# A change to a kernel

A Trainium2 kernel in raw Bass for eight cores. Each change is traced through the code before it is run; then its result is given, and at the end why.

## The inputs

From the reference program:

~~~python
D_MODEL = 1024
BATCH = 8
SEQ = 4096
DEPTH = 1
DEC_BATCH = 2
DEC_SEQ = 16384
PAST_LEN = 128
ATTN_WIDTH = D_MODEL // 2
CONV_WIDTH = D_MODEL - ATTN_WIDTH
HEAD_DIM = 64
N_ATTN_HEADS = ATTN_WIDTH // HEAD_DIM
ATTN_CONFIGS = ((128, 1), (512, 4), (2048, 16))
BLK = 64
CONV_K = 3
D_FF = ((int(math.ceil(8 * D_MODEL / 3)) + 255) // 256) * 256
IN_WIDTH = 3 * ATTN_WIDTH + 3 * CONV_WIDTH
ALPHA = (2.0 * DEPTH) ** 0.25
BETA = (8.0 * DEPTH) ** -0.25
LN_EPS = 1e-5
NEG = -1e30
kernel_name = "hymba_dilated_attn_shortconv_deepnorm_encoder"
def setup_inputs(seed: int = 0) -> dict:
    key = jax.random.key(seed)
    ks = jax.random.split(key, 16)
    f32 = jnp.float32
    nrm = lambda k, s: jax.random.normal(k, s, dtype=f32)
    return {
        "x_prompt": nrm(ks[0], (BATCH, SEQ, D_MODEL)),
        "x_sample": nrm(ks[1], (DEC_BATCH, DEC_SEQ, D_MODEL)),
        "w_in": nrm(ks[2], (D_MODEL, IN_WIDTH)) * D_MODEL ** -0.5,
        "conv_w": nrm(ks[3], (CONV_K, CONV_WIDTH)) * CONV_K ** -0.5,
        "g_attn": 1.0 + 0.02 * nrm(ks[4], (ATTN_WIDTH,)),
        "g_conv": 1.0 + 0.02 * nrm(ks[5], (CONV_WIDTH,)),
        "w_o": nrm(ks[6], (D_MODEL, D_MODEL)) * (D_MODEL ** -0.5) * BETA,
        "ln1_g": 1.0 + 0.02 * nrm(ks[7], (D_MODEL,)),
        "ln1_b": 0.02 * nrm(ks[8], (D_MODEL,)),
        "w_gate": nrm(ks[9], (D_MODEL, D_FF)) * D_MODEL ** -0.5,
        "w_up": nrm(ks[10], (D_MODEL, D_FF)) * D_MODEL ** -0.5,
        "w_down": nrm(ks[11], (D_FF, D_MODEL)) * (D_FF ** -0.5) * BETA,
        "ln2_g": 1.0 + 0.02 * nrm(ks[12], (D_MODEL,)),
        "ln2_b": 0.02 * nrm(ks[13], (D_MODEL,)),
    }
~~~

## The kernel

This version passes the check below. Parts that the changes do not touch are left out, as marked.

~~~python
import math
from contextlib import ExitStack
import numpy as np
import concourse.bass as bass
import concourse.mybir as mybir
from concourse.bass_utils import run_bass_kernel_spmd
F32 = mybir.dt.float32
BF16 = mybir.dt.bfloat16
ALU = mybir.AluOpType
AF = mybir.ActivationFunctionType
D = 1024
DFF = 2816
NF = DFF // 128
NOWN = 8192
WIN = 6144
HALO = 1024
ALPHA = 2.0 ** 0.25
LN_EPS = 1e-5
NEGB = -30000.0
NMB = 117
CFG = (1, 4, 16)
class _Op:
    __slots__ = ("eng", "fn", "deps", "signal", "ordinal", "dma_key", "dma_ord")
    def __init__(self, eng, fn):
        self.eng = eng
        self.fn = fn
        self.deps = []
        self.signal = False
        self.ordinal = 0
        self.dma_key = None
        self.dma_ord = 0
class Prog:
    ENGS = ("tensor", "vector", "scalar", "gpsimd", "sync")
    def __init__(self, nc, es, dma_keys):
# ... lines 35 to 39 left out
        self.esem = {e: es.enter_context(nc.semaphore("pe_" + e)) for e in self.ENGS}
        self.dsem = {k: es.enter_context(nc.semaphore("dq_%d" % i)) for i, k in enumerate(dma_keys)}
# ... lines 42 to 46 left out
        self.nops = 0
    def op(self, eng, fn, reads=(), writes=(), dma=None):
        o = _Op(eng, fn)
        deps = []
        for r in reads:
            w = self.last_w.get(r)
            if w is not None:
                deps.append(w)
        for wk in writes:
            w = self.last_w.get(wk)
            if w is not None:
                deps.append(w)
            deps.extend(self.readers.get(wk, ()))
        if self.barrier_deps[eng]:
            deps.extend(self.barrier_deps[eng])
            self.barrier_deps[eng] = []
        seen = set()
        for d in deps:
            if id(d) in seen:
                continue
            seen.add(id(d))
            if d.dma_key is None and d.eng == "tensor" and eng == "tensor" and dma is None:
                continue
            o.deps.append(d)
            d.signal = True
        if dma is not None:
            o.dma_key = dma
            self.dma_counts[dma] += 1
            o.dma_ord = self.dma_counts[dma]
            o.signal = True
            self.last_dma[dma] = o
        self.pending[eng].append(o)
        self.last_op[eng] = o
        for r in reads:
            self.readers.setdefault(r, []).append(o)
        for wk in writes:
            self.last_w[wk] = o
            self.readers[wk] = []
        self.nops += 1
        return o
    def flush(self, final=False):
# ... lines 88 to 102 left out
        def run(en, eng):
# ... lines 104 to 124 left out
            if final:
                for k, n in self.dma_counts.items():
                    if n and waited.get(("d", k), 0) < 16 * n and en in ("sync",):
                        eng.wait_ge(dsem[k], 16 * n)
        with nc.Block() as block:
            @block.tensor
            def _(e):
                run("tensor", e)
            @block.vector
            def _(e):
                run("vector", e)
            @block.scalar
            def _(e):
                run("scalar", e)
            @block.gpsimd
            def _(e):
                run("gpsimd", e)
            @block.sync
            def _(e):
                run("sync", e)
# ... lines 145 to 148 left out
        for e in self.ENGS:
            self.barrier_deps[e] = list(bar)
def sl(start, n, step=1):
    return slice(start, start + (n - 1) * step + 1, step)
def build_nc(phases=("1a", "1b", "2"), dbg=False):
    SK = "ExternalOutput" if dbg else "Internal"
    nc = bass.Bass("TRN2", target_bir_lowering=False)
    dt = nc.dram_tensor
    xo = dt("xo", [NOWN, D], F32, kind="ExternalInput").ap()
    xh = dt("xh", [2 * HALO, D], F32, kind="ExternalInput").ap()
    mb_d = dt("mb", [128, 2 * NMB], F32, kind="ExternalInput").ap()
    etab_d = dt("etab", [128, 3 * 4 * 512], F32, kind="ExternalInput").ap()
    ident_d = dt("ident", [128, 128], F32, kind="ExternalInput").ap()
    w_in_d = dt("w_in", [D, 3 * D], F32, kind="ExternalInput").ap()
    w_o_d = dt("w_o", [D, D], F32, kind="ExternalInput").ap()
    w_gate_d = dt("w_gate", [D, DFF], F32, kind="ExternalInput").ap()
    w_up_d = dt("w_up", [D, DFF], F32, kind="ExternalInput").ap()
    w_down_d = dt("w_down", [DFF, D], F32, kind="ExternalInput").ap()
    cw_d = dt("cw", [128, 12], F32, kind="ExternalInput").ap()
    gcol_d = dt("gcol", [128, 8], F32, kind="ExternalInput").ap()
    lnp_d = dt("lnp", [128, 4 * D], F32, kind="ExternalInput").ap()
    lncol_d = dt("lncol", [128, 16], F32, kind="ExternalInput").ap()
    yo = dt("yo", [NOWN, D], F32, kind="ExternalOutput").ap()
    qs = dt("qs", [4, 128, NOWN], BF16, kind=SK).ap()
    ks = dt("ks", [4, 128, 2 * WIN], BF16, kind=SK).ap()
    vs = dt("vs", [4, 128, 2 * WIN], BF16, kind=SK).ap()
    ys = dt("ys", [4, 128, NOWN], BF16, kind=SK).ap()
    ats = dt("ats", [4, 128, NOWN], BF16, kind=SK).ap()
    wgu = dt("wgu", [NF, 128, 2 * 8 * 128], BF16, kind=SK).ap()
    dma_keys = (["xt%d" % i for i in range(8)] + ["st%d" % i for i in range(12)] + ["yst0", "yst1", "zero"]
                + ["c_%s" % n for n in ("mb", "et", "id", "cw", "gc", "ln", "win", "wo", "wo2", "wd", "lc")]
                + ["wgu_c%d" % i for i in range(4)]
                + ["ld_q0", "ld_q1", "ld_k0", "ld_k1", "ld_v0", "ld_v1", "at0", "at1"]
                + ["a2_0", "a2_1", "y2_0", "y2_1", "x2_0", "x2_1", "x2_2", "x2_3", "wr0", "wr1", "wr2", "wr3",
                   "o2_0", "o2_1"])
    with ExitStack() as top:
        P = Prog(nc, top, dma_keys)
        identf = top.enter_context(nc.sbuf_tensor("identf", [128, 128], F32))
        identb = top.enter_context(nc.sbuf_tensor("identb", [128, 128], BF16))
        mbt = top.enter_context(nc.sbuf_tensor("mbt", [128, 2 * NMB], F32))
        cwt = top.enter_context(nc.sbuf_tensor("cwt", [128, 12], F32))
        gct = top.enter_context(nc.sbuf_tensor("gct", [128, 8], F32))
        lnc = top.enter_context(nc.sbuf_tensor("lnc", [128, 16], F32))
        def PS(b):
            return ("ps", b)
        P.op("sync", lambda e: e.dma_start(out=identf[:], in_=ident_d), writes=["identf"], dma="c_id")
        P.op("sync", lambda e: e.dma_start(out=mbt[:], in_=mb_d), writes=["mbt"], dma="c_mb")
        P.op("sync", lambda e: e.dma_start(out=cwt[:], in_=cw_d), writes=["cwt"], dma="c_cw")
        P.op("sync", lambda e: e.dma_start(out=gct[:], in_=gcol_d), writes=["gct"], dma="c_gc")
        P.op("sync", lambda e: e.dma_start(out=lnc[:], in_=lncol_d), writes=["lnc"], dma="c_lc")
        P.op("vector", lambda e: e.tensor_copy(out=identb[:], in_=identf[:]), reads=["identf"], writes=["identb"])
        with ExitStack() as s1:
          if "1a" in phases:
            sb = lambda name, shape, dtp: s1.enter_context(nc.sbuf_tensor("a_" + name, shape, dtp))
            ps = [s1.enter_context(nc.psum_tensor("psa%d" % i, [128, 512], F32)) for i in range(8)]
            win = sb("win", [128, 8, 3 * D], BF16)
            xt = [sb("xt%d" % i, [128, D], F32) for i in range(8)]
            xT = [sb("xT%d" % i, [128, 8, 512], BF16) for i in range(2)]
            st = [sb("st%d" % i, [128, 512], BF16) for i in range(12)]
            gcs = [sb("gcs%d" % i, [128, 512], F32) for i in range(2)]
            hb = [sb("hb%d" % i, [128, 4, 514], F32) for i in range(3)]
            gbb = [sb("gbb%d" % i, [128, 4, 512], F32) for i in range(2)]
            ct = sb("ct", [128, 4, 512], F32)
            t0 = sb("t0", [128, 4, 512], F32)
            yst = [sb("yst%d" % i, [128, 4, 512], BF16) for i in range(2)]
            zt = sb("zt", [128, 1024], BF16)
            for cb in (1, 2, 0, 5, 3, 4):
                P.op("gpsimd", (lambda cb: lambda e: e.dma_start(out=win[:, :, cb * 512:(cb + 1) * 512], in_=w_in_d[:, cb * 512:(cb + 1) * 512].rearrange("(k p) n -> p k n", p=128)))(cb),
                     writes=[("win", cb), "win_ser"], dma="c_win")
            for f in range(NF if "nowgu" not in phases else 0):
                for g, wsrc in enumerate((w_gate_d, w_up_d)):
                    src = wsrc[:, f * 128:(f + 1) * 128].rearrange("(k p) n -> p k n", p=128)
                    dst = wgu[f, :, g * 1024:(g + 1) * 1024].rearrange("p (k n) -> p k n", k=8)
                    P.op("gpsimd", (lambda dst, src: lambda e: e.dma_start(out=dst, in_=src))(dst, src),
                         writes=[("wgu_all", (2 * f + g) % 4)], dma="wgu_c%d" % ((2 * f + g) % 4))
            P.op("vector", lambda e: e.memset(zt[:], 0.0), writes=["zt"])
            for hp in range(4):
                for side in (0, WIN - HALO):
                    for dst_t in (ks, vs):
                        P.op("sync", (lambda d_: lambda e: e.dma_start(out=d_, in_=zt[:]))(dst_t[hp, :, side:side + HALO]),
                             reads=["zt"], dma="zero")
            cnt = {"xt": 0, "st": 0, "tpb": 0, "pjb": 0, "gcs": 0, "yst": 0, "alt": 0}
            def evac(dst, src, psb, reads=(), writes=()):
                cnt["alt"] += 1
                if cnt["alt"] % 2:
                    P.op("scalar", lambda e: e.activation(out=dst, in_=src, func=AF.Copy), reads=reads, writes=[PS(psb)] + list(writes))
                else:
                    P.op("vector", lambda e: e.tensor_copy(out=dst, in_=src), reads=reads, writes=[PS(psb)] + list(writes))
            def conv_finalize(c, n, slot_h, slot_g):
                h = hb[slot_h]
                ysl = cnt["yst"] % 2
                cnt["yst"] += 1
                for j in range(4):
                    hk, gk = ("hb", slot_h, j), ("gbb", slot_g, j)
                    P.op("gpsimd", (lambda j: lambda e: e.tensor_scalar(out=ct[:, j, :], in0=h[:, j, 1:513], scalar1=cwt[:, 3 * j + 1:3 * j + 2], scalar2=0.0, op0=ALU.mult, op1=ALU.add))(j),
                         reads=[hk, "cwt"], writes=[("ct", j)])
                    P.op("gpsimd", (lambda j: lambda e: e.tensor_scalar(out=t0[:, j, :], in0=h[:, j, 0:512], scalar1=cwt[:, 3 * j:3 * j + 1], scalar2=0.0, op0=ALU.mult, op1=ALU.add))(j),
                         reads=[hk, ("hbg", slot_h), "cwt"], writes=[("t0", j)])
                    P.op("gpsimd", (lambda j: lambda e: e.tensor_tensor(out=ct[:, j, :], in0=ct[:, j, :], in1=t0[:, j, :], op=ALU.add))(j),
                         reads=[("t0", j)], writes=[("ct", j)])
                    P.op("gpsimd", (lambda j: lambda e: e.tensor_scalar(out=t0[:, j, :], in0=h[:, j, 2:514], scalar1=cwt[:, 3 * j + 2:3 * j + 3], scalar2=0.0, op0=ALU.mult, op1=ALU.add))(j),
                         reads=[hk, ("hbg", slot_h), "cwt"], writes=[("t0", j)])
                    P.op("gpsimd", (lambda j: lambda e: e.tensor_tensor(out=ct[:, j, :], in0=ct[:, j, :], in1=t0[:, j, :], op=ALU.add))(j),
                         reads=[("t0", j)], writes=[("ct", j)])
                    P.op("gpsimd", (lambda j: lambda e: e.tensor_tensor(out=yst[ysl][:, j, :], in0=ct[:, j, :], in1=gbb[slot_g][:, j, :], op=ALU.mult))(j),
                         reads=[("ct", j), gk], writes=[("yst", ysl)])
                g0 = c * 4096 + (n - 2) * 512
                for j in range(4):
                    P.op("sync", (lambda j: lambda e: e.dma_start(out=ys[j, :, g0:g0 + 512], in_=yst[ysl][:, j, :]))(j),
                         reads=[("yst", ysl)], dma="yst%d" % ysl)
            def tile_src(c, n):
                if 2 <= n <= 9:
                    return xo, c * 4096 + (n - 2) * 512
                if n < 2:
                    return xh, n * 512
                return xh, HALO + (n - 10) * 512
            all_tiles = []
            for c in range(2 if "notiles" not in phases else 0):
                tl = list(range(2, 10)) if c == 0 else list(range(12))
                if "fewtiles" in phases:
                    tl = tl[:2]
                if ("c0only" in phases and c == 1) or ("c1only" in phases and c == 0):
                    continue
                all_tiles += [(c, n) for n in tl]
            def xload(ti):
                if ti >= len(all_tiles):
                    return
                c_, n_ = all_tiles[ti]
                src_, r0_ = tile_src(c_, n_)
                for tt in range(4):
                    xs = (ti * 4 + tt) % 8
                    P.op("sync", (lambda xs, rr, src_: lambda e: e.dma_start(out=xt[xs][:], in_=src_[rr:rr + 128, :]))(xs, r0_ + tt * 128, src_),
                         writes=[("xt", xs)], dma="xt%d" % xs)
            xload(0)
            xload(1)
            tile_ctr = [0]
            for c in range(2 if "notiles" not in phases else 0):
                tiles = list(range(2, 10)) if c == 0 else list(range(12))
                if "fewtiles" in phases:
                    tiles = tiles[:2]
                if "c0only" in phases and c == 1:
                    continue
                if "c1only" in phases and c == 0:
                    continue
                prev_h = None
                for n in tiles:
                    own = 2 <= n <= 9
                    if own:
                        src, r0 = xo, c * 4096 + (n - 2) * 512
                    elif n < 2:
                        src, r0 = xh, n * 512
                    else:
                        src, r0 = xh, HALO + (n - 10) * 512
                    xTs = (c * 12 + n) % 2
                    ti = tile_ctr[0]
                    tile_ctr[0] += 1
                    for tt in range(4):
                        xs = (ti * 4 + tt) % 8
                        for kg in range(2):
                            b = cnt["tpb"] % 2
                            cnt["tpb"] += 1
                            for kk in range(4):
                                k = kg * 4 + kk
                                P.op("tensor", (lambda b, kk, xs, k: lambda e: e.transpose(out=ps[b][:, kk * 128:(kk + 1) * 128], in_=xt[xs][:, k * 128:(k + 1) * 128], identity=identf[:]))(b, kk, xs, k),
                                     reads=[("xt", xs), "identf"], writes=[PS(b)])
                            evac(xT[xTs][:, kg * 4:(kg + 1) * 4, tt * 128:(tt + 1) * 128],
                                 ps[b][:, :].rearrange("p (k t) -> p k t", k=4), b, writes=[("xT", xTs, tt, kg)])
                    xload(ti + 2)
                    need_uc = own or (c == 1 and n in (1, 10))
                    groups = []
                    if own:
                        groups += [("q", j) for j in range(4)]
                    groups += [("k", j) for j in range(4)] + [("v", j) for j in range(4)]
                    if need_uc:
                        hs = n % 3
                        gs = n % 2
                    for kind, j in groups:
                        col0 = {"q": 0, "k": 512, "v": 1024}[kind] + j * 128
                        b = 2 + cnt["pjb"] % 6
                        cnt["pjb"] += 1
                        for k in range(8):
                            P.op("tensor", (lambda b, k, col0, xTs: lambda e: e.matmul(ps[b][:, :], lhsT=win[:, k, col0:col0 + 128], rhs=xT[xTs][:, k, :], start=(k == 0), stop=(k == 7)))(b, k, col0, xTs),
                                 reads=[("win", col0 // 512)] + [("xT", xTs, t_, k // 4) for t_ in range(4)], writes=[PS(b)])
                        ss = cnt["st"] % 12
                        cnt["st"] += 1
                        evac(st[ss][:], ps[b][:, :], b, writes=[("st", ss)])
                        if kind == "q":
                            dst = qs[j, :, c * 4096 + (n - 2) * 512: c * 4096 + (n - 1) * 512]
                        elif kind == "k":
                            dst = ks[j, :, c * WIN + n * 512: c * WIN + (n + 1) * 512]
                        else:
                            dst = vs[j, :, c * WIN + n * 512: c * WIN + (n + 1) * 512]
                        P.op("sync", (lambda dst, ss: lambda e: e.dma_start(out=dst, in_=st[ss][:]))(dst, ss),
                             reads=[("st", ss)], dma="st%d" % ss)
                    if need_uc:
                        for j in range(4):
                            bgc = 2 + cnt["pjb"] % 6
                            cnt["pjb"] += 1
                            col0 = 2560 + j * 128
                            for k in range(8):
                                P.op("tensor", (lambda b, k, col0, xTs: lambda e: e.matmul(ps[b][:, :], lhsT=win[:, k, col0:col0 + 128], rhs=xT[xTs][:, k, :], start=(k == 0), stop=(k == 7)))(bgc, k, col0, xTs),
                                     reads=[("win", col0 // 512)] + [("xT", xTs, t_, k // 4) for t_ in range(4)], writes=[PS(bgc)])
                            gsl = cnt["gcs"] % 2
                            cnt["gcs"] += 1
                            P.op("scalar", (lambda gsl, b: lambda e: e.activation(out=gcs[gsl][:], in_=ps[b][:, :], func=AF.Copy))(gsl, bgc),
                                 writes=[PS(bgc), ("gcs", gsl)])
                            bu = 2 + cnt["pjb"] % 6
                            cnt["pjb"] += 1
                            col0 = 1536 + j * 128
                            for k in range(8):
                                P.op("tensor", (lambda b, k, col0, xTs: lambda e: e.matmul(ps[b][:, :], lhsT=win[:, k, col0:col0 + 128], rhs=xT[xTs][:, k, :], start=(k == 0), stop=(k == 7)))(bu, k, col0, xTs),
                                     reads=[("win", col0 // 512)] + [("xT", xTs, t_, k // 4) for t_ in range(4)], writes=[PS(bu)])
                            P.op("vector", (lambda hs, j, b, gsl: lambda e: e.tensor_tensor(out=hb[hs][:, j, 1:513], in0=ps[b][:, :], in1=gcs[gsl][:], op=ALU.mult))(hs, j, bu, gsl),
                                 reads=[("gcs", gsl)], writes=[PS(bu), ("hb", hs, j)])
                            if own:
                                bg = 2 + cnt["pjb"] % 6
                                cnt["pjb"] += 1
                                col0 = 2048 + j * 128
                                for k in range(8):
                                    P.op("tensor", (lambda b, k, col0, xTs: lambda e: e.matmul(ps[b][:, :], lhsT=win[:, k, col0:col0 + 128], rhs=xT[xTs][:, k, :], start=(k == 0), stop=(k == 7)))(bg, k, col0, xTs),
                                         reads=[("win", col0 // 512)] + [("xT", xTs, t_, k // 4) for t_ in range(4)], writes=[PS(bg)])
                                P.op("scalar", (lambda gs, j, b: lambda e: e.activation(out=gbb[gs][:, j, :], in_=ps[b][:, :], func=AF.Copy))(gs, j, bg),
                                     writes=[PS(bg), ("gbb", gs, j)])
                        hkeys = [("hb", hs, j) for j in range(4)]
                        if prev_h is not None and prev_h[0] == n - 1:
                            ph = prev_h[1]
                            P.op("vector", (lambda hs, ph: lambda e: e.tensor_copy(out=hb[hs][:, :, 0:1], in_=hb[ph][:, :, 512:513]))(hs, ph),
                                 reads=[("hb", ph, j) for j in range(4)], writes=[("hbg", hs)])
                            P.op("vector", (lambda hs, ph: lambda e: e.tensor_copy(out=hb[ph][:, :, 513:514], in_=hb[hs][:, :, 1:2]))(hs, ph),
                                 reads=hkeys, writes=[("hbg", ph)])
                            if 2 <= n - 1 <= 9:
                                conv_finalize(c, n - 1, ph, (n - 1) % 2)
                        else:
                            P.op("vector", (lambda hs: lambda e: e.memset(hb[hs][:, :, 0:1], 0.0))(hs), writes=[("hbg", hs)])
                        prev_h = (n, hs)
                        if c == 0 and n == 9:
                            P.op("vector", (lambda hs: lambda e: e.memset(hb[hs][:, :, 513:514], 0.0))(hs), writes=[("hbg", hs)])
                            conv_finalize(c, 9, hs, 9 % 2)
            P.flush()
        with ExitStack() as s2:
          if "1b" in phases:
            sb = lambda name, shape, dtp: s2.enter_context(nc.sbuf_tensor("b_" + name, shape, dtp))
            ps = [None] * 8
            for i in (0, 1, 4, 5, 6, 7):
                ps[i] = s2.enter_context(nc.psum_tensor("psb%d" % i, [128, 512], F32))
            psb16 = {i: s2.enter_context(nc.psum_tensor("psh%d" % i, [128, 1024], BF16)) for i in (2, 3)}
            et = sb("et", [128, 3 * 4, 2, 256], BF16)
            Qp = [sb("Qp%d" % i, [128, 2, 4096], BF16) for i in range(2)]
            Kp = [sb("Kp%d" % i, [128, WIN], BF16) for i in range(2)]
            Vp = [sb("Vp%d" % i, [128, WIN], BF16) for i in range(2)]
            acc = [sb("acc%d" % i, [128, 4096], F32) for i in range(2)]
            rec = sb("rec", [128, 1024], F32)
            At = [sb("At%d" % i, [128, 4096], BF16) for i in range(2)]
            PT = [sb("PT%d" % i, [128, 2, 256], BF16) for i in range(8)]
# ... lines 403 to 416 left out
            for c in range(1 if bsmall else 2):
                for hp in range(1 if bsmall else 4):
# ... lines 419 to 421 left out
                    for di, d in enumerate(CFG):
                        Q = 512 if d < 16 else 256
# ... lines 424 to 509 left out
            SKEW = 4
# ... lines 511 to 516 left out
        with ExitStack() as s3:
          if "2" in phases:
            sb = lambda name, shape, dtp: s3.enter_context(nc.sbuf_tensor("c_" + name, shape, dtp))
            ps = [s3.enter_context(nc.psum_tensor("psc%d" % i, [128, 512], F32)) for i in range(8)]
            wd = sb("wd", [128, NF, D], BF16)
            wo = sb("wo", [128, 8, D], BF16)
# ... lines 523 to 555 left out
            def defer(n, fn):
                deferred.append([n, fn])
            def tick():
                for it_ in deferred:
                    it_[0] -= 1
                due = [it_ for it_ in deferred if it_[0] <= 0]
                for it_ in due:
                    deferred.remove(it_)
                    it_[1]()
            def layernorm(src, dst, gi, eps, src_keys, dst_key, gb_eng, si, apply_gb=True, pre=None, post=None, delay=0):
                st_, mv_, sc_ = stats[si], mv[si], sc[si]
                kk = lambda n: (n, si)
                def stage_a():
                    if pre is not None:
                        pre()
                    for hh in range(2):
                        P.op("vector", (lambda hh: lambda e: e.bn_stats(out=st_[:, hh, :], in_=src[:, hh * 512:(hh + 1) * 512]))(hh),
                             reads=src_keys, writes=[kk("stats%d" % hh)])
                    P.op("vector", lambda e: e.bn_aggr(out=mv_[:], in_=st_[:].rearrange("p a s -> p (a s)")), reads=[kk("stats0"), kk("stats1")], writes=[kk("mv")])
                    P.op("vector", lambda e: e.tensor_scalar(out=sc_[:, 0:1], in0=mv_[:, 1:2], scalar1=eps, scalar2=None, op0=ALU.add), reads=[kk("mv")], writes=[kk("sc0")])
                def stage_b():
                    P.op("scalar", lambda e: e.activation(out=sc_[:, 1:2], in_=sc_[:, 0:1], func=AF.Sqrt), reads=[kk("sc0")], writes=[kk("sc1")])
# ... lines 578 to 595 left out
            NB = NOWN // 512 if "p2small" not in phases else 2
            x1T_keys = [("x1T", tt) for tt in range(4)]
            def front_start(tb):
                g0, bs = tb * 512, tb % 2
                for j in range(4):
                    P.op("sync", (lambda j, bs, g0: lambda e: e.dma_start(out=A2[bs][:, j, :], in_=ats[j, :, g0:g0 + 512]))(j, bs, g0), writes=[("A2", bs)], dma="a2_%d" % bs)
                    P.op("sync", (lambda j, bs, g0: lambda e: e.dma_start(out=Y2[bs][:, j, :], in_=ys[j, :, g0:g0 + 512]))(j, bs, g0), writes=[("Y2", bs)], dma="y2_%d" % bs)
                x2_load(tb, 0)
                x2_load(tb, 1)
            def front_sq(tb):
                bs = tb % 2
                P.op("scalar", (lambda bs: lambda e: e.activation(out=sq[:, 0:4, :], in_=A2[bs][:], func=AF.Square))(bs), reads=[("A2", bs)], writes=["sqA"])
                P.op("gpsimd", (lambda bs: lambda e: e.tensor_tensor(out=sq[:, 4:8, :], in0=Y2[bs][:], in1=Y2[bs][:], op=ALU.mult))(bs), reads=[("Y2", bs)], writes=["sqB"])
            def front_ssq(tb):
                for tt in range(4):
                    for ab in range(2):
                        for j in range(4):
                            P.op("tensor", (lambda tt, ab, j: lambda e: e.matmul(ps[3][:, tt * 2 + ab:tt * 2 + ab + 1], lhsT=sq[:, ab * 4 + j, tt * 128:(tt + 1) * 128], rhs=ones[:, 0:1], start=(j == 0), stop=(j == 3)))(tt, ab, j),
                                 reads=["sqA" if ab == 0 else "sqB", "ones"], writes=[PS(3)])
                P.op("vector", lambda e: e.tensor_scalar(out=rs[:], in0=ps[3][:, 0:8], scalar1=ALPHA * ALPHA / 512.0, scalar2=LN_EPS * ALPHA * ALPHA, op0=ALU.mult, op1=ALU.add), writes=[PS(3), "rs"])
                P.op("scalar", lambda e: e.activation(out=rs[:], in_=rs[:], func=AF.Sqrt), writes=["rs"])
                P.op("vector", lambda e: e.reciprocal(out=rs[:], in_=rs[:]), writes=["rs"])
            def x2_load(tb, tt):
                xs = (tb * 4 + tt) % 3
                g = tb * 512 + tt * 128
                P.op("sync", (lambda xs, g: lambda e: e.dma_start(out=x2[xs][:], in_=xo[g:g + 128, :]))(xs, g), writes=[("x2", xs)], dma="x2_%d" % xs)
# ... lines 622 to 660 left out
            def wload(gidx):
                if gidx >= NB * NF:
                    return
                ws, f = gidx % 4, gidx % NF
                P.op("sync", (lambda ws, f: lambda e: e.dma_start(out=wr[ws][:].rearrange("p g k n -> p (g k n)"), in_=wgu[f, :, :]))(ws, f), writes=[("wr", ws)], dma="wr%d" % ws)
# ... lines 666 to 696 left out
            def down_ln(tb, tt):
                g = tb * 512 + tt * 128
                os_ = cnt["ob"] % 2
                cnt["ob"] += 1
                def store():
                    P.op("sync", (lambda os_, g: lambda e: e.dma_start(out=yo[g:g + 128, :], in_=ob[os_][:]))(os_, g), reads=[("ob", os_)], dma="o2_%d" % os_)
                layernorm(zb2[:], ob[os_][:], 2, LN_EPS, [("zb2", 0), ("zb2", 1)], ("ob", os_), "gpsimd", 1, post=store, delay=0)
# ... lines 704 to 729 left out
        P.flush(final=True)
    return nc
def _etab():
    slopes = np.array([2.0 ** (-8.0 * (h + 1) / 8) for h in range(8)], dtype=np.float64)
    a = np.arange(128)[:, None]
    b = np.arange(256)[None, :]
    band = ((b - a) >= 0) & ((b - a) <= 128)
    dist = np.abs(b - a - 64).astype(np.float64)
    out = np.zeros((128, 3, 4, 2, 256), dtype=np.float32)
    for di, d in enumerate(CFG):
        for hp in range(4):
            for h2 in range(2):
                out[:, di, hp, h2, :] = np.where(band, np.exp(-slopes[2 * hp + h2] * d * dist), 0.0)
    return np.ascontiguousarray(out.reshape(128, -1))
def _maskbias(valid):
    mb = np.zeros((128, 2 * NMB), dtype=np.float32)
    a = np.arange(128)
    for c in range(2):
        col = c * NMB
        for d, (k00, ntile) in zip(CFG, ((960, 33), (192, 9), (0, 3))):
            for r in range(d):
                for j in range(ntile):
                    w = (k00 + 128 * j + a) * d + r
                    mb[:, col] = np.where(valid[c][w], 0.0, NEGB)
                    col += 1
        assert col == (c + 1) * NMB
    return mb
_NC_CACHE = {}
def kernel(x_prompt, x_sample, w_in, conv_w, g_attn, g_conv, w_o, ln1_g, ln1_b, w_gate, w_up, w_down, ln2_g, ln2_b):
    f32 = lambda a: np.ascontiguousarray(np.asarray(a, dtype=np.float32))
    x_prompt, x_sample = f32(x_prompt), f32(x_sample)
    S2 = x_sample.shape[1]
    etab = _etab()
    ident = np.eye(128, dtype=np.float32)
    cw = f32(np.asarray(conv_w).reshape(3, 4, 128).transpose(2, 1, 0).reshape(128, 12))
    gcol = f32(np.concatenate([np.asarray(g_attn), np.asarray(g_conv)]).reshape(8, 128).T)
    lnp = f32(np.broadcast_to(np.stack([np.asarray(ln1_g), np.asarray(ln1_b), np.asarray(ln2_g), np.asarray(ln2_b)]).reshape(1, 4 * D), (128, 4 * D)))
    lncol = f32(np.concatenate([np.asarray(ln1_g).reshape(8, 128), np.asarray(ln1_b).reshape(8, 128)], axis=0).T)
    shared = {"lncol": lncol, "etab": etab, "ident": ident, "w_in": f32(w_in), "w_o": f32(w_o), "w_gate": f32(w_gate), "w_up": f32(w_up),
              "w_down": f32(w_down), "cw": cw, "gcol": gcol, "lnp": lnp}
    in_maps = []
    for c in range(8):
        s, qd = c // 4, c % 4
        own0 = 4096 * qd
        xo = np.concatenate([x_prompt[c], x_sample[s, own0:own0 + 4096]], axis=0)
        xh = np.zeros((2 * HALO, D), dtype=np.float32)
        valid = np.zeros((2, WIN), dtype=bool)
        valid[0, HALO:HALO + 4096] = True
        valid[1, HALO:HALO + 4096] = True
        if own0 - HALO >= 0:
            xh[0:HALO] = x_sample[s, own0 - HALO:own0]
            valid[1, 0:HALO] = True
        if own0 + 4096 + HALO <= S2:
            xh[HALO:] = x_sample[s, own0 + 4096:own0 + 4096 + HALO]
            valid[1, HALO + 4096:] = True
        m = dict(shared)
        m.update({"xo": np.ascontiguousarray(xo), "xh": xh, "mb": _maskbias(valid)})
        in_maps.append(m)
    if "nc" not in _NC_CACHE:
        _NC_CACHE["nc"] = build_nc()
    res = run_bass_kernel_spmd(_NC_CACHE["nc"], in_maps, core_ids=list(range(8)))
    y_prompt = np.empty_like(x_prompt)
    y_sample = np.empty_like(x_sample)
    for c in range(8):
        yo = np.asarray(res.results[c]["yo"], dtype=np.float32)
        y_prompt[c] = yo[0:4096]
        s, qd = c // 4, c % 4
# ... lines 797 to 799 left out
~~~

## The check

Each version is built for the chip and then run in the instruction-level simulator with its race detector on. The run must end, and the outputs must be finite and agree with the reference within bounds. A version can fail by a data race, a semaphore race, a deadlock, NaN or inf, wrong values, a read of memory that it has not written, or a refusal by the build. The simulator fills memory that was never written with NaN and refuses most reads of bytes that still belong to an earlier tile.

## Change 1, to the kernel above

~~~diff
--- before.py
+++ after.py
@@ -155,14 +155,13 @@
     nc = bass.Bass("TRN2", target_bir_lowering=False)
     dt = nc.dram_tensor
     xo = dt("xo", [NOWN, D], F32, kind="ExternalInput").ap()
-    xh = dt("xh", [2 * HALO, D], F32, kind="ExternalInput").ap()
     mb_d = dt("mb", [128, 2 * NMB], F32, kind="ExternalInput").ap()
     etab_d = dt("etab", [128, 3 * 4 * 512], F32, kind="ExternalInput").ap()
     ident_d = dt("ident", [128, 128], F32, kind="ExternalInput").ap()
-    w_in_d = dt("w_in", [D, 3 * D], F32, kind="ExternalInput").ap()
+    w_in_d = dt("w_in", [6, 128, 8 * 512], F32, kind="ExternalInput").ap()
+    xt_d = dt("xt", [20, 128, 8 * 512], F32, kind="ExternalInput").ap()
+    w_gu_d = dt("w_gu", [NF, 128, 2 * 8 * 128], F32, kind="ExternalInput").ap()
     w_o_d = dt("w_o", [D, D], F32, kind="ExternalInput").ap()
-    w_gate_d = dt("w_gate", [D, DFF], F32, kind="ExternalInput").ap()
-    w_up_d = dt("w_up", [D, DFF], F32, kind="ExternalInput").ap()
     w_down_d = dt("w_down", [DFF, D], F32, kind="ExternalInput").ap()
     cw_d = dt("cw", [128, 12], F32, kind="ExternalInput").ap()
     gcol_d = dt("gcol", [128, 8], F32, kind="ExternalInput").ap()
@@ -175,8 +174,8 @@
     ys = dt("ys", [4, 128, NOWN], BF16, kind=SK).ap()
     ats = dt("ats", [4, 128, NOWN], BF16, kind=SK).ap()
     wgu = dt("wgu", [NF, 128, 2 * 8 * 128], BF16, kind=SK).ap()
-    dma_keys = (["xt%d" % i for i in range(8)] + ["st%d" % i for i in range(12)] + ["yst0", "yst1", "zero"]
-                + ["c_%s" % n for n in ("mb", "et", "id", "cw", "gc", "ln", "win", "wo", "wo2", "wd", "lc")]
+    dma_keys = (["xt%d" % i for i in range(3)] + ["c_win%d" % i for i in range(6)] + ["st%d" % i for i in range(12)] + ["yst0", "yst1", "zero"]
+                + ["c_%s" % n for n in ("mb", "et", "id", "cw", "gc", "ln", "wo", "wo2", "wd", "lc")]
                 + ["wgu_c%d" % i for i in range(4)]
                 + ["ld_q0", "ld_q1", "ld_k0", "ld_k1", "ld_v0", "ld_v1", "at0", "at1"]
                 + ["a2_0", "a2_1", "y2_0", "y2_1", "x2_0", "x2_1", "x2_2", "x2_3", "wr0", "wr1", "wr2", "wr3",
@@ -198,13 +197,13 @@
         P.op("sync", lambda e: e.dma_start(out=lnc[:], in_=lncol_d), writes=["lnc"], dma="c_lc")
         P.op("vector", lambda e: e.tensor_copy(out=identb[:], in_=identf[:]), reads=["identf"], writes=["identb"])
         with ExitStack() as s1:
-          if "1a" in phases:
             sb = lambda name, shape, dtp: s1.enter_context(nc.sbuf_tensor("a_" + name, shape, dtp))
             ps = [s1.enter_context(nc.psum_tensor("psa%d" % i, [128, 512], F32)) for i in range(8)]
-            win = sb("win", [128, 8, 3 * D], BF16)
-            xt = [sb("xt%d" % i, [128, D], F32) for i in range(8)]
-            xT = [sb("xT%d" % i, [128, 8, 512], BF16) for i in range(2)]
-            st = [sb("st%d" % i, [128, 512], BF16) for i in range(12)]
+            win = sb("win", [128, 6, 8, 512], BF16)
+            NXT = 3
+            xT = [sb("xT%d" % i, [128, 8, 512], BF16) for i in range(NXT)]
+            NST = 12
+            st = [sb("st%d" % i, [128, 512], BF16) for i in range(NST)]
             gcs = [sb("gcs%d" % i, [128, 512], F32) for i in range(2)]
             hb = [sb("hb%d" % i, [128, 4, 514], F32) for i in range(3)]
             gbb = [sb("gbb%d" % i, [128, 4, 512], F32) for i in range(2)]
@@ -212,28 +211,43 @@
             t0 = sb("t0", [128, 4, 512], F32)
             yst = [sb("yst%d" % i, [128, 4, 512], BF16) for i in range(2)]
             zt = sb("zt", [128, 1024], BF16)
-            for cb in (1, 2, 0, 5, 3, 4):
-                P.op("gpsimd", (lambda cb: lambda e: e.dma_start(out=win[:, :, cb * 512:(cb + 1) * 512], in_=w_in_d[:, cb * 512:(cb + 1) * 512].rearrange("(k p) n -> p k n", p=128)))(cb),
-                     writes=[("win", cb), "win_ser"], dma="c_win")
-            for f in range(NF if "nowgu" not in phases else 0):
-                for g, wsrc in enumerate((w_gate_d, w_up_d)):
-                    src = wsrc[:, f * 128:(f + 1) * 128].rearrange("(k p) n -> p k n", p=128)
-                    dst = wgu[f, :, g * 1024:(g + 1) * 1024].rearrange("p (k n) -> p k n", k=8)
-                    P.op("gpsimd", (lambda dst, src: lambda e: e.dma_start(out=dst, in_=src))(dst, src),
-                         writes=[("wgu_all", (2 * f + g) % 4)], dma="wgu_c%d" % ((2 * f + g) % 4))
+            all_tiles = [(0, n) for n in range(2, 10)] + [(1, n) for n in range(12)]
+            def wload_in(cb):
+                P.op("gpsimd", lambda e: e.dma_start(out=win[:, cb, :, :].rearrange("p k n -> p (k n)"), in_=w_in_d[cb]), writes=[("win", cb)], dma="c_win%d" % cb)
+            def xload(ti):
+                if ti < len(all_tiles):
+                    xs = ti % NXT
+                    P.op("gpsimd", lambda e: e.dma_start(out=xT[xs][:].rearrange("p k t -> p (k t)"), in_=xt_d[ti]), writes=[("xT", xs)], dma="xt%d" % xs)
+            def wgu_cast(f):
+                if f < NF:
+                    P.op("gpsimd", lambda e: e.dma_start(out=wgu[f], in_=w_gu_d[f]), writes=[("wgu", f)], dma="wgu_c%d" % (f % 4))
+            wload_in(1)
+            xload(0)
+            for cb in (2, 0):
+                wload_in(cb)
+            xload(1)
+            for cb in (5, 3, 4):
+                wload_in(cb)
+            xload(2)
             P.op("vector", lambda e: e.memset(zt[:], 0.0), writes=["zt"])
             for hp in range(4):
                 for side in (0, WIN - HALO):
                     for dst_t in (ks, vs):
-                        P.op("sync", (lambda d_: lambda e: e.dma_start(out=d_, in_=zt[:]))(dst_t[hp, :, side:side + HALO]),
-                             reads=["zt"], dma="zero")
-            cnt = {"xt": 0, "st": 0, "tpb": 0, "pjb": 0, "gcs": 0, "yst": 0, "alt": 0}
-            def evac(dst, src, psb, reads=(), writes=()):
+                        P.op("sync", (lambda d_: lambda e: e.dma_start(out=d_, in_=zt[:]))(dst_t[hp, :, side:side + HALO]), reads=["zt"], dma="zero")
+            cnt = {"st": 0, "pjb": 0, "gcs": 0, "yst": 0, "alt": 0}
+            def evac(dst, src, psb, writes):
                 cnt["alt"] += 1
                 if cnt["alt"] % 2:
-                    P.op("scalar", lambda e: e.activation(out=dst, in_=src, func=AF.Copy), reads=reads, writes=[PS(psb)] + list(writes))
+                    P.op("scalar", lambda e: e.activation(out=dst, in_=src, func=AF.Copy), writes=[PS(psb)] + writes)
                 else:
-                    P.op("vector", lambda e: e.tensor_copy(out=dst, in_=src), reads=reads, writes=[PS(psb)] + list(writes))
+                    P.op("vector", lambda e: e.tensor_copy(out=dst, in_=src), writes=[PS(psb)] + writes)
+            def proj(cb, j, xs):
+                b = cnt["pjb"] % 8
+                cnt["pjb"] += 1
+                for k in range(8):
+                    P.op("tensor", (lambda k: lambda e: e.matmul(ps[b][:, :], lhsT=win[:, cb, k, j * 128:(j + 1) * 128], rhs=xT[xs][:, k, :], start=(k == 0), stop=(k == 7)))(k),
+                         reads=[("win", cb), ("xT", xs)], writes=[PS(b)])
+                return b
             def conv_finalize(c, n, slot_h, slot_g):
                 h = hb[slot_h]
                 ysl = cnt["yst"] % 2
@@ -256,134 +270,56 @@
                 for j in range(4):
                     P.op("sync", (lambda j: lambda e: e.dma_start(out=ys[j, :, g0:g0 + 512], in_=yst[ysl][:, j, :]))(j),
                          reads=[("yst", ysl)], dma="yst%d" % ysl)
-            def tile_src(c, n):
-                if 2 <= n <= 9:
-                    return xo, c * 4096 + (n - 2) * 512
-                if n < 2:
-                    return xh, n * 512
-                return xh, HALO + (n - 10) * 512
-            all_tiles = []
-            for c in range(2 if "notiles" not in phases else 0):
-                tl = list(range(2, 10)) if c == 0 else list(range(12))
-                if "fewtiles" in phases:
-                    tl = tl[:2]
-                if ("c0only" in phases and c == 1) or ("c1only" in phases and c == 0):
-                    continue
-                all_tiles += [(c, n) for n in tl]
-            def xload(ti):
-                if ti >= len(all_tiles):
-                    return
-                c_, n_ = all_tiles[ti]
-                src_, r0_ = tile_src(c_, n_)
-                for tt in range(4):
-                    xs = (ti * 4 + tt) % 8
-                    P.op("sync", (lambda xs, rr, src_: lambda e: e.dma_start(out=xt[xs][:], in_=src_[rr:rr + 128, :]))(xs, r0_ + tt * 128, src_),
-                         writes=[("xt", xs)], dma="xt%d" % xs)
-            xload(0)
-            xload(1)
-            tile_ctr = [0]
-            for c in range(2 if "notiles" not in phases else 0):
-                tiles = list(range(2, 10)) if c == 0 else list(range(12))
-                if "fewtiles" in phases:
-                    tiles = tiles[:2]
-                if "c0only" in phases and c == 1:
-                    continue
-                if "c1only" in phases and c == 0:
-                    continue
-                prev_h = None
-                for n in tiles:
-                    own = 2 <= n <= 9
-                    if own:
-                        src, r0 = xo, c * 4096 + (n - 2) * 512
-                    elif n < 2:
-                        src, r0 = xh, n * 512
-                    else:
-                        src, r0 = xh, HALO + (n - 10) * 512
-                    xTs = (c * 12 + n) % 2
-                    ti = tile_ctr[0]
-                    tile_ctr[0] += 1
-                    for tt in range(4):
-                        xs = (ti * 4 + tt) % 8
-                        for kg in range(2):
-                            b = cnt["tpb"] % 2
-                            cnt["tpb"] += 1
-                            for kk in range(4):
-                                k = kg * 4 + kk
-                                P.op("tensor", (lambda b, kk, xs, k: lambda e: e.transpose(out=ps[b][:, kk * 128:(kk + 1) * 128], in_=xt[xs][:, k * 128:(k + 1) * 128], identity=identf[:]))(b, kk, xs, k),
-                                     reads=[("xt", xs), "identf"], writes=[PS(b)])
-                            evac(xT[xTs][:, kg * 4:(kg + 1) * 4, tt * 128:(tt + 1) * 128],
-                                 ps[b][:, :].rearrange("p (k t) -> p k t", k=4), b, writes=[("xT", xTs, tt, kg)])
-                    xload(ti + 2)
-                    need_uc = own or (c == 1 and n in (1, 10))
-                    groups = []
-                    if own:
-                        groups += [("q", j) for j in range(4)]
-                    groups += [("k", j) for j in range(4)] + [("v", j) for j in range(4)]
-                    if need_uc:
-                        hs = n % 3
-                        gs = n % 2
-                    for kind, j in groups:
-                        col0 = {"q": 0, "k": 512, "v": 1024}[kind] + j * 128
-                        b = 2 + cnt["pjb"] % 6
-                        cnt["pjb"] += 1
-                        for k in range(8):
-                            P.op("tensor", (lambda b, k, col0, xTs: lambda e: e.matmul(ps[b][:, :], lhsT=win[:, k, col0:col0 + 128], rhs=xT[xTs][:, k, :], start=(k == 0), stop=(k == 7)))(b, k, col0, xTs),
-                                 reads=[("win", col0 // 512)] + [("xT", xTs, t_, k // 4) for t_ in range(4)], writes=[PS(b)])
-                        ss = cnt["st"] % 12
+            def store_st(dst, ss):
+                P.op("sync", lambda e: e.dma_start(out=dst, in_=st[ss][:]), reads=[("st", ss)], dma="st%d" % ss)
+            prev_h = None
+            for ti, (c, n) in enumerate(all_tiles):
+                own = 2 <= n <= 9
+                edge = c == 1 and n in (1, 10)
+                xs = ti % NXT
+                if ti == 8:
+                    prev_h = None
+                for kind, cb in (("k", 1), ("v", 2)) + ((("q", 0),) if own else ()):
+                    for j in range(4):
+                        b = proj(cb, j, xs)
+                        ss = cnt["st"] % NST
                         cnt["st"] += 1
-                        evac(st[ss][:], ps[b][:, :], b, writes=[("st", ss)])
+                        evac(st[ss][:], ps[b][:, :], b, [("st", ss)])
                         if kind == "q":
                             dst = qs[j, :, c * 4096 + (n - 2) * 512: c * 4096 + (n - 1) * 512]
-                        elif kind == "k":
-                            dst = ks[j, :, c * WIN + n * 512: c * WIN + (n + 1) * 512]
                         else:
-                            dst = vs[j, :, c * WIN + n * 512: c * WIN + (n + 1) * 512]
-                        P.op("sync", (lambda dst, ss: lambda e: e.dma_start(out=dst, in_=st[ss][:]))(dst, ss),
-                             reads=[("st", ss)], dma="st%d" % ss)
-                    if need_uc:
-                        for j in range(4):
-                            bgc = 2 + cnt["pjb"] % 6
-                            cnt["pjb"] += 1
-                            col0 = 2560 + j * 128
-                            for k in range(8):
-                                P.op("tensor", (lambda b, k, col0, xTs: lambda e: e.matmul(ps[b][:, :], lhsT=win[:, k, col0:col0 + 128], rhs=xT[xTs][:, k, :], start=(k == 0), stop=(k == 7)))(bgc, k, col0, xTs),
-                                     reads=[("win", col0 // 512)] + [("xT", xTs, t_, k // 4) for t_ in range(4)], writes=[PS(bgc)])
-                            gsl = cnt["gcs"] % 2
-                            cnt["gcs"] += 1
-                            P.op("scalar", (lambda gsl, b: lambda e: e.activation(out=gcs[gsl][:], in_=ps[b][:, :], func=AF.Copy))(gsl, bgc),
-                                 writes=[PS(bgc), ("gcs", gsl)])
-                            bu = 2 + cnt["pjb"] % 6
-                            cnt["pjb"] += 1
-                            col0 = 1536 + j * 128
-                            for k in range(8):
-                                P.op("tensor", (lambda b, k, col0, xTs: lambda e: e.matmul(ps[b][:, :], lhsT=win[:, k, col0:col0 + 128], rhs=xT[xTs][:, k, :], start=(k == 0), stop=(k == 7)))(bu, k, col0, xTs),
-                                     reads=[("win", col0 // 512)] + [("xT", xTs, t_, k // 4) for t_ in range(4)], writes=[PS(bu)])
-                            P.op("vector", (lambda hs, j, b, gsl: lambda e: e.tensor_tensor(out=hb[hs][:, j, 1:513], in0=ps[b][:, :], in1=gcs[gsl][:], op=ALU.mult))(hs, j, bu, gsl),
-                                 reads=[("gcs", gsl)], writes=[PS(bu), ("hb", hs, j)])
-                            if own:
-                                bg = 2 + cnt["pjb"] % 6
-                                cnt["pjb"] += 1
-                                col0 = 2048 + j * 128
-                                for k in range(8):
-                                    P.op("tensor", (lambda b, k, col0, xTs: lambda e: e.matmul(ps[b][:, :], lhsT=win[:, k, col0:col0 + 128], rhs=xT[xTs][:, k, :], start=(k == 0), stop=(k == 7)))(bg, k, col0, xTs),
-                                         reads=[("win", col0 // 512)] + [("xT", xTs, t_, k // 4) for t_ in range(4)], writes=[PS(bg)])
-                                P.op("scalar", (lambda gs, j, b: lambda e: e.activation(out=gbb[gs][:, j, :], in_=ps[b][:, :], func=AF.Copy))(gs, j, bg),
-                                     writes=[PS(bg), ("gbb", gs, j)])
-                        hkeys = [("hb", hs, j) for j in range(4)]
-                        if prev_h is not None and prev_h[0] == n - 1:
-                            ph = prev_h[1]
-                            P.op("vector", (lambda hs, ph: lambda e: e.tensor_copy(out=hb[hs][:, :, 0:1], in_=hb[ph][:, :, 512:513]))(hs, ph),
-                                 reads=[("hb", ph, j) for j in range(4)], writes=[("hbg", hs)])
-                            P.op("vector", (lambda hs, ph: lambda e: e.tensor_copy(out=hb[ph][:, :, 513:514], in_=hb[hs][:, :, 1:2]))(hs, ph),
-                                 reads=hkeys, writes=[("hbg", ph)])
-                            if 2 <= n - 1 <= 9:
-                                conv_finalize(c, n - 1, ph, (n - 1) % 2)
-                        else:
-                            P.op("vector", (lambda hs: lambda e: e.memset(hb[hs][:, :, 0:1], 0.0))(hs), writes=[("hbg", hs)])
-                        prev_h = (n, hs)
-                        if c == 0 and n == 9:
-                            P.op("vector", (lambda hs: lambda e: e.memset(hb[hs][:, :, 513:514], 0.0))(hs), writes=[("hbg", hs)])
-                            conv_finalize(c, 9, hs, 9 % 2)
+                            dst = {"k": ks, "v": vs}[kind][j, :, c * WIN + n * 512: c * WIN + (n + 1) * 512]
+                        store_st(dst, ss)
+                if own or edge:
+                    hs, gs = n % 3, n % 2
+                    for j in range(4):
+                        b = proj(5, j, xs)
+                        gsl = cnt["gcs"] % 2
+                        cnt["gcs"] += 1
+                        P.op("scalar", (lambda gsl, b: lambda e: e.activation(out=gcs[gsl][:], in_=ps[b][:, :], func=AF.Copy))(gsl, b), writes=[PS(b), ("gcs", gsl)])
+                        b = proj(3, j, xs)
+                        P.op("vector", (lambda j, b, gsl: lambda e: e.tensor_tensor(out=hb[hs][:, j, 1:513], in0=ps[b][:, :], in1=gcs[gsl][:], op=ALU.mult))(j, b, gsl),
+                             reads=[("gcs", gsl)], writes=[PS(b), ("hb", hs, j)])
+                        if own:
+                            b = proj(4, j, xs)
+                            P.op("scalar", (lambda j, b: lambda e: e.activation(out=gbb[gs][:, j, :], in_=ps[b][:, :], func=AF.Copy))(j, b), writes=[PS(b), ("gbb", gs, j)])
+                    hkeys = [("hb", hs, j) for j in range(4)]
+                    if prev_h is not None:
+                        ph = prev_h
+                        P.op("vector", lambda e: e.tensor_copy(out=hb[hs][:, :, 0:1], in_=hb[ph][:, :, 512:513]), reads=[("hb", ph, j) for j in range(4)], writes=[("hbg", hs)])
+                        P.op("vector", lambda e: e.tensor_copy(out=hb[ph][:, :, 513:514], in_=hb[hs][:, :, 1:2]), reads=hkeys, writes=[("hbg", ph)])
+                        if 2 <= n - 1 <= 9:
+                            conv_finalize(c, n - 1, ph, (n - 1) % 2)
+                    else:
+                        P.op("vector", lambda e: e.memset(hb[hs][:, :, 0:1], 0.0), writes=[("hbg", hs)])
+                    prev_h = hs
+                    if c == 0 and n == 9:
+                        P.op("vector", lambda e: e.memset(hb[hs][:, :, 513:514], 0.0), writes=[("hbg", hs)])
+                        conv_finalize(c, 9, hs, 9 % 2)
+                xload(ti + NXT)
+                if ti >= 2:
+                    wgu_cast(2 * (ti - 2))
+                    wgu_cast(2 * (ti - 2) + 1)
             P.flush()
         with ExitStack() as s2:
           if "1b" in phases:
@@ -765,7 +701,8 @@
     gcol = f32(np.concatenate([np.asarray(g_attn), np.asarray(g_conv)]).reshape(8, 128).T)
     lnp = f32(np.broadcast_to(np.stack([np.asarray(ln1_g), np.asarray(ln1_b), np.asarray(ln2_g), np.asarray(ln2_b)]).reshape(1, 4 * D), (128, 4 * D)))
     lncol = f32(np.concatenate([np.asarray(ln1_g).reshape(8, 128), np.asarray(ln1_b).reshape(8, 128)], axis=0).T)
-    shared = {"lncol": lncol, "etab": etab, "ident": ident, "w_in": f32(w_in), "w_o": f32(w_o), "w_gate": f32(w_gate), "w_up": f32(w_up),
+    shared = {"lncol": lncol, "etab": etab, "ident": ident, "w_in": f32(np.asarray(w_in).reshape(8, 128, 6, 512).transpose(2, 1, 0, 3).reshape(6, 128, 4096)), "w_o": f32(w_o),
+              "w_gu": f32(np.stack([np.asarray(w_gate).reshape(8, 128, NF, 128), np.asarray(w_up).reshape(8, 128, NF, 128)]).transpose(3, 2, 0, 1, 4).reshape(NF, 128, 2048)),
               "w_down": f32(w_down), "cw": cw, "gcol": gcol, "lnp": lnp}
     in_maps = []
     for c in range(8):
@@ -783,7 +720,9 @@
             xh[HALO:] = x_sample[s, own0 + 4096:own0 + 4096 + HALO]
             valid[1, HALO + 4096:] = True
         m = dict(shared)
-        m.update({"xo": np.ascontiguousarray(xo), "xh": xh, "mb": _maskbias(valid)})
+        xt = np.concatenate([xo[0:4096], xh[0:HALO], xo[4096:], xh[HALO:]], axis=0)
+        xt = xt.reshape(20, 512, 8, 128).transpose(0, 3, 2, 1).reshape(20, 128, 4096)
+        m.update({"xo": np.ascontiguousarray(xo), "xt": np.ascontiguousarray(xt), "mb": _maskbias(valid)})
         in_maps.append(m)
     if "nc" not in _NC_CACHE:
         _NC_CACHE["nc"] = build_nc()
~~~

### Trace

1. The diff, hunk by hunk.
 - Inputs: `xh`, `w_gate`, `w_up` go. `w_in` becomes [6,128,4096], `xt` [20,128,4096] and `w_gu` [22,128,2048] arrive.
 - `dma_keys`: eight `xt` become three, and one `c_win` becomes six.
 - SBUF: `xt` is dropped, `xT` has three slots, `win` is [128,6,8,512].
 - Loads: `wload_in`, `xload`, `wgu_cast` on the gpsimd queue, with cast.
 - `evac` loses `reads`. `proj` rotates over eight PSUM banks.
 - Main loop: one loop over 20 tiles. The transposes are gone, groups run k, v, q, and the conv part is rewritten with shorter lambdas.
 - Host: builds `w_in`, `w_gu`, `xt`.

2. Semaphore count: -8+3 for `xt`, +6-1 for `c_win`, net 0. Each new key serves one buffer or slot: `c_win%d` per block, `xt%d` per slot. The `wgu_c` DMAs write distinct rows of `wgu`, and no printed op inside the phase reads them. The count is unchanged.

3. Host layout of `xt`. Rows are xo[0:4096] (tiles 0-7), xh[0:1024] (8, 9), xo[4096:] (10-17), xh[1024:] (18, 19). `all_tiles` gives (0,2..9), then (1,0..11): ti=8 is (1,0), ti=10 is (1,2), ti=18 is (1,10). The transpose (0,3,2,1) gives [tile, p, k, t] with feature k*128+p, which matches `xT[xs][:, k, :]`. The sizes agree.

4. Host layout of the weights. `w_in.reshape(8,128,6,512).transpose(2,1,0,3)` is [cb, p, k, n]. Blocks 0,1,2 are q,k,v; 5,3,4 replace columns 2560, 1536 and 2048, as `col0//512` did. `w_gu` stacks to [g,k,p,f,n] and transposes by (3,2,0,1,4) to [f,p,g,k,n], the order that `wload` unpacks as "p g k n". This closes.

5. Are the gpsimd DMAs legal? They cast F32 to BF16, which the Trainium skill's DMA page ties to the GpSimd queue, and they are issued there. Per partition, 4096 elements run to 4096 elements. `wgu_cast` runs f = 0,1 at ti=2 up to 20,21 at ti=12; later calls fall to `if f < NF`. All 22 rows get written.

6. xT slot reuse: `xload(ti + NXT)` follows the tile's projections in program order and writes ("xT", ti%3). `P.op` adds that key's readers, the tensor ops, as deps. Tile 0 reuses slot 0 at ti=3; the last load is ti=16, loading 19. Closed by `deps.extend(self.readers.get(wk, ()))`.

7. PSUM: `proj` takes b = pjb%8 and writes PS(b), and each evacuation also lists PS(b) under writes. Reuse of a bank eight projections later depends on the evacuation. Each group is 512 fp32, one bank, with start at k=0. No bank is shared by two open groups.

8. SBUF: `win` stays 8*3072*2 = 49152 bytes. `xt` (32768) and two `xT` (16384) give way to three `xT` (24576). The total shrinks.

9. When does a lambda run? `P.op` stores `o.fn = fn` and appends to `pending`; nothing printed there calls it, and `flush` defines `run` and launches it from the engine blocks. The body of `run` is left out, but `fn` is passed the engine handle that the block supplies, so the call comes at `P.flush()`, after the 20-tile loop. Which names do the new lambdas take late?
 - `wload_in`, `xload`, `wgu_cast`, `proj`, `evac`, `store_st` use their own parameters or locals: fixed per call.
 - `conv_finalize` uses h, ysl, slot_g, g0: local per call.
 - The main loop's conv lambdas do not sit in a function. `(lambda j, b, gsl: lambda e: e.tensor_tensor(out=hb[hs][...` binds j, b, gsl but not `hs`. `(lambda j, b: ... gbb[gs]` does not bind `gs`. The two edge copies bind neither `hs` nor `ph`. The removed code passed `hs`, `ph` and `gs` as arguments.

10. What are the values at flush? The last trip into `if own or edge` is (1,10): hs = 10%3 = 1, gs = 0, ph = 9%3 = 0. Tile (1,11) is neither own nor edge and leaves them. So every recorded product goes to hb[1], every gate to gbb[0], every left-edge copy goes hb[0] column 512 to hb[1] column 0, and every right-edge copy goes hb[1] column 1 to hb[0] column 513. The keys were computed at record time and still name slots 2, 0, 1.

11. Trip ti=0, (0,2): products go to hb[1] columns 1:513, gates to gbb[0], and the memset hits hb[1] column 0. Trip ti=1, (0,3): products go to hb[1] again. Then `in_=hb[ph][:, :, 512:513]` reads hb[0] column 512. Who wrote it? No op writes hb[0] except column 513. That byte range has no writer in the whole phase, and phase 1a follows only small constant loads. This is a read of memory never written, on every schedule.

12. Next, `conv_finalize(0, 2, 2, 0)` reads hb[2] columns 0:514 on gpsimd. No op writes hb[2] at all, so all four j of that tile are unwritten too, and the product goes through `yst` to `ys`. Tiles n=3, 6, 9 likewise read hb[0], and odd tiles read gbb[1], never written.

13. Do races come earlier? At ti=1 the scalar write meant for gbb[1] lands in gbb[0] at j=3. The gpsimd read of gbb[0] j=3 by tile 2's finalize waits on the vector edge copy, which follows scalar's gcs j=3 but not its gbb j=3 write: unordered. Also hb[1] read by tile 4's finalize meets tile 6's products, whose key waits name slot 0 only. Both are real, but both come after the vector copy of step 11 or rest on the gpsimd chain that starts behind it. Repeated vector writes to hb[1] at tiles 2 and 3 are ordered through the PSUM bank waits.

14. Weighing: inputs, banks, loads and layouts hold. The late-bound `hs`, `ph`, `gs` break the conv branch. Ranked first is the edge copy's read of unwritten hb[0], then hb[2] in the first finalize, certain on any schedule; the races come behind. The forecast is a failure by a read of memory that was never written.

Verdict before the run: it reads memory that it has not written, or goes out of bounds (chance of passing: 3 in 100).

### Result

The version read memory that it had not written, or went out of bounds.

~~~text
RuntimeError: Attempt to read data for sbuf tensor a_hb2 (id: 32) accessed memory that's uninitialized
~~~

## Trying a fix

Steps 9, 10 and 12 found this fault. `a_hb2` is `hb[2]`, which late-bound `hs` and `ph` leave unwritten while `conv_finalize(0, 2, 2, 0)` reads it. The repair binds `hs`, `gs` and `ph` when recording in every conv lambda, both memsets included, and keeps the three-slot rotation.

~~~diff
--- before.py
+++ after.py
@@ -299,21 +299,21 @@
                         P.op("scalar", (lambda gsl, b: lambda e: e.activation(out=gcs[gsl][:], in_=ps[b][:, :], func=AF.Copy))(gsl, b), writes=[PS(b), ("gcs", gsl)])
                         b = proj(3, j, xs)
-                        P.op("vector", (lambda j, b, gsl: lambda e: e.tensor_tensor(out=hb[hs][:, j, 1:513], in0=ps[b][:, :], in1=gcs[gsl][:], op=ALU.mult))(j, b, gsl),
+                        P.op("vector", (lambda hs, j, b, gsl: lambda e: e.tensor_tensor(out=hb[hs][:, j, 1:513], in0=ps[b][:, :], in1=gcs[gsl][:], op=ALU.mult))(hs, j, b, gsl),
                              reads=[("gcs", gsl)], writes=[PS(b), ("hb", hs, j)])
                         if own:
                             b = proj(4, j, xs)
-                            P.op("scalar", (lambda j, b: lambda e: e.activation(out=gbb[gs][:, j, :], in_=ps[b][:, :], func=AF.Copy))(j, b), writes=[PS(b), ("gbb", gs, j)])
+                            P.op("scalar", (lambda gs, j, b: lambda e: e.activation(out=gbb[gs][:, j, :], in_=ps[b][:, :], func=AF.Copy))(gs, j, b), writes=[PS(b), ("gbb", gs, j)])
                     hkeys = [("hb", hs, j) for j in range(4)]
                     if prev_h is not None:
                         ph = prev_h
-                        P.op("vector", lambda e: e.tensor_copy(out=hb[hs][:, :, 0:1], in_=hb[ph][:, :, 512:513]), reads=[("hb", ph, j) for j in range(4)], writes=[("hbg", hs)])
-                        P.op("vector", lambda e: e.tensor_copy(out=hb[ph][:, :, 513:514], in_=hb[hs][:, :, 1:2]), reads=hkeys, writes=[("hbg", ph)])
+                        P.op("vector", (lambda hs, ph: lambda e: e.tensor_copy(out=hb[hs][:, :, 0:1], in_=hb[ph][:, :, 512:513]))(hs, ph), reads=[("hb", ph, j) for j in range(4)], writes=[("hbg", hs)])
+                        P.op("vector", (lambda hs, ph: lambda e: e.tensor_copy(out=hb[ph][:, :, 513:514], in_=hb[hs][:, :, 1:2]))(hs, ph), reads=hkeys, writes=[("hbg", ph)])
                         if 2 <= n - 1 <= 9:
                             conv_finalize(c, n - 1, ph, (n - 1) % 2)
                     else:
-                        P.op("vector", lambda e: e.memset(hb[hs][:, :, 0:1], 0.0), writes=[("hbg", hs)])
+                        P.op("vector", (lambda hs: lambda e: e.memset(hb[hs][:, :, 0:1], 0.0))(hs), writes=[("hbg", hs)])
                     prev_h = hs
                     if c == 0 and n == 9:
-                        P.op("vector", lambda e: e.memset(hb[hs][:, :, 513:514], 0.0), writes=[("hbg", hs)])
+                        P.op("vector", (lambda hs: lambda e: e.memset(hb[hs][:, :, 513:514], 0.0))(hs), writes=[("hbg", hs)])
                         conv_finalize(c, 9, hs, 9 % 2)
                 xload(ti + NXT)
~~~

Each conv op now addresses the slots its dependency keys name, so `hb[2]`, `hb[0]` and `gbb[1]` are written before `conv_finalize` reads them, and the races of step 13 go too. The patch adds no op, buffer or semaphore. What remains is a second fault hidden behind this one: the unordered `wgu_c` casts sharing a semaphore, or a host layout slip. The casts' rows are disjoint and the layouts were checked, so a pass is likely. Chance of passing: 91 in 100.

The patched version passed the check.

The run confirms that binding `hs`, `gs` and `ph` at record time cures the fault, and that no second fault lay behind it in the simulator; the patched version was not run on a chip. The patch adds no wait and gives up no part of the change. Only the shorter form of six lambdas goes. The six bindings were run together, so none is proven alone, and the races of step 13 were not run by themselves.

## Why change 1 failed

A Python closure looks up a free name when it is called, not when it is made. A stored op therefore has to bind its buffer slots when it is recorded, as its keys are. The removed code did so by passing `hs`, `ph` and `gs` as lambda arguments. By the code a chip would be harmed: the convolution would take stale bytes and tiles from wrong slots (not run).

The trace in hindsight. Steps 9, 10 and 12 decided the case and hold. Steps 13 and 14 misorder the events: "the gpsimd chain that starts behind it" and "Ranked first is the edge copy's read of unwritten hb[0]". The first `ct` op lists `reads=[hk, "cwt"]` and not `("hbg", slot_h)`, so its `hb` dependency is the product of tile 0 and not the edge copy at the end of tile 1. The buffer that the message names fits that. Step 9 rested partly on the left-out body of `run`; the results bear it out. Step 6 names the wrong tile in "Tile 0 reuses slot 0 at ti=3": tile 3 reuses slot 0 through the load recorded at the end of ti=0; its conclusion holds. In the patched version slots and keys agree again, and the detector reported no race.

To carry over. When a change shortens lambdas that a recorder stores and runs after the loop, check that each name they use and the loop rebinds before they run, such as a buffer slot, is bound as an argument or in a per-call function, since keys computed at record time can still look right.
